# A change to a kernel

A Trainium2 kernel in raw Bass. Each change is traced through the code before it is run; then its result is given, and at the end why.

## The inputs

From the reference program:

~~~python
D_MODEL = 1024
BATCH = 1
SEQ = 1024
DEPTH = 1
DEC_BATCH = 8
DEC_SEQ = 8
PAST_LEN = 4096
PAGE_SIZE = 128
POOL_WINDOWS = (2, 4, 8, 16)
POOL_GROUPS = len(POOL_WINDOWS)
POOL_GROUP_DIM = D_MODEL // 8
POOL_DIM = POOL_GROUPS * POOL_GROUP_DIM
POOL_STATE = max(POOL_WINDOWS) - 1
N_HEADS = 8
QK_NOPE = 64
QK_ROPE = 32
QK_HEAD = QK_NOPE + QK_ROPE
V_HEAD = 64
Q_LORA = 384
KV_LORA = 256
ATTN_DIM = N_HEADS * V_HEAD
ROPE_THETA = 10000.0
SCALE = QK_HEAD ** -0.5
Q_BLOCK = 128
NEG = -1e30
N_BRANCH = 2
OFF_KV = Q_LORA
OFF_KR = OFF_KV + KV_LORA
OFF_POOL = OFF_KR + QK_ROPE
OFF_GATE = OFF_POOL + POOL_DIM
IN_COLS = OFF_GATE + N_BRANCH * D_MODEL
PEER_HEADS = 8
PEER_NKEYS = 128
PEER_EXPERTS = PEER_NKEYS * PEER_NKEYS
PEER_QDIM = 256
PEER_HALF = PEER_QDIM // 2
PEER_TOPK = 16
PEER_BLOCK = 128
EPS = 1e-6
kernel_name = 'pool_mla_peer_hybrid_step'
~~~

The reference program's inputs, by name, type and shape:

~~~text
x_prompt: float32 [1, 1024, 1024]
x_sample: float32 [8, 8, 1024]
cache_ckv: float32 [1, 320, 128, 256]
cache_krope: float32 [1, 320, 128, 32]
state_pool: float32 [1, 8, 15, 512]
page_table: int32 [8, 32]
norm1_w: float32 [1, 1024]
w_in: float32 [1, 1024, 3232]
q_lat_norm_w: float32 [1, 384]
w_q_up: float32 [1, 384, 8, 96]
kv_lat_norm_w: float32 [1, 256]
w_uk: float32 [1, 256, 8, 64]
w_uv: float32 [1, 256, 8, 64]
q_norm_w: float32 [1, 96]
k_norm_w: float32 [1, 96]
w_attn_br: float32 [1, 512, 1024]
pool_lin_w: float32 [1, 4, 128, 128]
pool_scale: float32 [1, 512]
w_pool_br: float32 [1, 512, 1024]
w_out: float32 [1, 1024, 1024]
norm2_w: float32 [1, 1024]
peer_w_q: float32 [1, 1024, 2048]
peer_keys: float32 [1, 8, 2, 128, 128]
peer_u: float32 [1, 16384, 1024]
peer_v: float32 [1, 16384, 1024]
~~~

## The kernel

This version passes the check below. Parts that the changes do not touch are left out, as marked.

~~~python
from contextlib import ExitStack
import concourse.bass as bass
from concourse import mybir
F32 = mybir.dt.float32
U32 = mybir.dt.uint32
I32 = mybir.dt.int32
ALU = mybir.AluOpType
ACT = mybir.ActivationFunctionType
AX = mybir.AxisListType.X
ds = bass.ds
D, SEQ, DB, DQ = 1024, 1024, 8, 8
P = 128
KD = D // P
NS = DB * DQ
TOK = SEQ + 2 * NS
NT = TOK // P
# ... lines 17 to 19 left out
H, DN, DR, DH = 8, 64, 32, 96
QL, KL = 384, 256
G, STATE = 4, 15
PAD = 16
PAGE, NPAGES, NPHYS = 128, 32, 320
GP = 4
GROUPS = NPAGES // GP
PGW = KL + 1 + DR
NK, TOPK = 128, 16
NEXP = NK * NK
ROUTES = PT * H + H // 2
NEG = -1e30
# ... lines 32 to 37 stand in the diff
        self.tensor = tensor
    def at(self, word, parts, *dims):
        n = 1
        for d in dims:
            n *= d
        v = self.tensor[0:parts, word:word + n]
        if len(dims) == 2:
# ... lines 45 to 48 left out
def wait_apart(eng, sem, value, met):
    value = eng.compute_val(value)
    eng.wait_ge(*met)
    eng.wait_ge(sem, value)
def one(ap):
    return ap.rearrange("p a b -> p (a b)")
def build(nc, I, O):
    with ExitStack() as ctx:
# ... lines 57 to 62 left out
        s_dram = nc.dram_tensor("key_scores", [P, NT * H, 2 * NK], F32, kind="Internal").ap()
        C = {}
# ... lines 65 to 111 left out
YALL = 0
# ... lines 113 to 115 left out
def project(env):
    nc, I, ar, C = env["nc"], env["I"], env["ar"], env["C"]
# ... lines 118 to 121 left out
    wuk = ar.at(w, P, 2, H * DN); w += 2 * H * DN
# ... lines 123 to 141 left out
    with ExitStack() as ctx:
        sem = env["early_sem"]
        ps = ctx.enter_context(nc.psum_tensor("ps_a", [P, 8, 512], F32))
        pj, ss, pa, pb = (ps[:, 2 * j:2 * j + 2, 0:NW] for j in range(4))
        loaded, x_in, xn_saved = sem("a_loaded"), sem("a_x_in"), sem("a_xn_saved")
# ... lines 147 to 154 left out
        def _(sp):
            sp.dma_start(env["const"][:, 0:CONST_COLS], I["consts"]).then_inc(loaded, 16)
            sp.dma_start(env["qk_norms"][:, :], I["qk_norms"]).then_inc(loaded, 16)
            sp.dma_start(wfront, I["w_front"]).then_inc(loaded, 16)
            sp.dma_start(wqup, I["w_q_up"]).then_inc(loaded, 16)
            sp.dma_start(wqsw, I["w_q_sw"]).then_inc(loaded, 16)
            sp.dma_start(wuk, I["w_uk"]).then_inc(loaded, 16)
            sp.wait_ge(loaded, 96)
# ... lines 163 to 176 left out
        def _(act):
            act.wait_ge(loaded, 96)
            with act.Fori(0, NN) as n:
                act.wait_ge(x_in, n * 16 + 16)
                for half in range(2):
                    act.wait_ge(sq_used, n * 4 + half)
                    nc.scalar.activation(sq[:, :, :], xt[:, 4 * half:4 * half + 4, :], ACT.Square).then_inc(sq_done, 1)
                act.wait_ge(sq_used, n * 4 + 2)
                act.wait_ge(unit_out, n * 16)
                nc.scalar.activation(rr[:, 0, :], ss[:, 0, :], ACT.Sqrt, bias=C["eps"], scale=1.0 / D).then_inc(std_done, 1)
                for j, (_, what, at) in enumerate(chunks):
# ... lines 188 to 190 left out
                    nc.scalar.activation(dst, pj[:, j % 2, :], ACT.Copy).then_inc(chunk_out, 1)
                    if j == 2:
                        nc.scalar.drain()
                        act.wait_ge(sq_used, n * 4 + 2)
                        nc.scalar.activation(sq[:, 0:3, :], qlat[:, :, :], ACT.Square).then_inc(sq_done, 1)
# ... lines 196 to 216 left out
                def unit_std(u):
# ... lines 218 to 222 left out
                    nc.scalar.activation(rr[0:DH, u % 2, :], ss[0:DH, u % 2, :], ACT.Sqrt, bias=C["eps"][0:DH],
                                         scale=1.0 / DH).then_inc(ustd_done, 1)
# ... lines 225 to 231 left out
        def _(pe):
            pe.wait_ge(loaded, 96)
            ones = C["ones"]
# ... lines 235 to 304 left out
        def _(dve):
            dve.wait_ge(loaded, 96)
            mul, add = ALU.mult, ALU.add
# ... lines 308 to 356 left out
def pool_and_values(env):
    nc, I, O, ar, C = (env[k] for k in ("nc", "I", "O", "ar", "C"))
# ... lines 359 to 371 left out
    with ExitStack() as ctx:
        sem = env["early_sem"]
        ps = ctx.enter_context(nc.psum_tensor("ps_b", [P, 8, 512], F32))
        loaded, stored, v_done, v_out = sem("b_loaded"), sem("b_stored"), sem("b_v_done"), sem("b_v_out")
# ... lines 376 to 403 left out
                nc.tensor.transpose(ps[:, 2, k * P:(k + 1) * P], cT[:, k, SEQ:TOK], C["ident"])
            nc.tensor.transpose(ps[:, 3, 0:DR], krT[64:96, SEQ:TOK], C["ident"][64:96, 64:96]).then_inc(rows_done, 1)
# ... lines 406 to 414 left out
        def _(act):
# ... lines 416 to 421 left out
            for g in range(G):
                for n in range(NZ):
                    i = g * NZ + n
                    act.wait_ge(lin_done, i + 1)
                    nc.scalar.activation(zl[:, g, n * NW:(n + 1) * NW], ps[:, 4 + i % 4, 0:NW], ACT.Copy,
                                         scale=C["pool_scale"][:, g:g + 1]).then_inc(zl_done, 1)
        @block.gpsimd
        def _(pool):
# ... lines 430 to 434 left out
            step = 0
            for g in range(G):
                src, ssrc = uP[:, g, 0:PAD + SEQ], us4[g]
# ... lines 438 to 466 left out
    nc, ar, C = env["nc"], env["ar"], env["C"]
# ... lines 468 to 483 left out
        q_copied, s_done, max_done, exp_done, t_done, t_out, pv_done, o_out = (
            sem("c_" + n) for n in ("q_copied", "s", "max", "exp", "t", "t_out", "pv", "o_out"))
# ... lines 486 to 510 left out
                        last = nc.tensor.transpose(PTp[:, j * P:(j + 1) * P], pr[:, i % 2, j * P:(j + 1) * P], C["ident"])
# ... lines 512 to 524 left out
                    last = nc.tensor.transpose(S[:, i % 2, k * P:(k + 1) * P], attn[:, i, k * P:(k + 1) * P], C["ident"])
# ... lines 526 to 554 left out
                def maxima(i):
                    dve.wait_ge(s_done, h * PT + i + 1)
                    W = (i + 1) * P
                    nc.vector.tensor_tensor(S[:, i % 2, W - P:W], S[:, i % 2, W - P:W], C["causal"], ALU.add)
                    nc.vector.drain()
                    nc.vector.tensor_reduce(out=negm[:, i % 2:i % 2 + 1], in_=S[:, i % 2, 0:W], axis=AX, op=ALU.max,
                                            negate=True).then_inc(max_done, 1)
# ... lines 562 to 569 left out
def sample_queries(env):
    nc, I, ar, C = env["nc"], env["I"], env["ar"], env["C"]
# ... lines 572 to 577 left out
    with ExitStack() as ctx:
        sem = lambda n: ctx.enter_context(nc.semaphore(n))
        ps = ctx.enter_context(nc.psum_tensor("ps_q", [P, 2, 512], F32))
        loaded, ql_done, ql_out, qr_done, shifted = (sem("q_" + n) for n in ("loaded", "ql", "ql_out", "qr", "shifted"))
# ... lines 582 to 616 left out
        self.tag, self.first, self.tiles, self.width, self.x_free = tag, first, tiles, width, x_free
        self.cols = tiles * P
        self.steps = self.cols // width
        self.attnT, self.zl = attnT, zl
        self.mixed, self.xn2T = ar.at(MT, P, KD, self.cols), ar.at(XN2T, P, KD, self.cols)
def merge(env, part):
# ... lines 623 to 632 left out
    with ExitStack() as ctx:
        sem = lambda n: ctx.enter_context(nc.semaphore("e_" + n + part.tag))
        ps = ctx.enter_context(nc.psum_tensor("ps_e" + part.tag, [P, 8, 512], F32))
# ... lines 636 to 686 left out
def residual(env, part):
    nc, I, ar, C = env["nc"], env["I"], env["ar"], env["C"]
    mixed, xn2T = part.mixed, part.xn2T
    yall, xn2 = ar.at(YALL, P, NT, D), ar.at(XN2, P, NT, D)
# ... lines 691 to 699 left out
    with ExitStack() as ctx:
        sem = lambda n: ctx.enter_context(nc.semaphore("f_" + n + part.tag))
        ps = ctx.enter_context(nc.psum_tensor("ps_f" + part.tag, [P, 8, 512], F32))
        loaded, x_in = sem("loaded"), [sem(f"x_in{s}") for s in range(2)]
        m_copied, h_done, h_out, std_done, xn_done, t_done, t_out = (
            sem(n) for n in ("m_copied", "h", "h_out", "std", "xn", "t", "t_out"))
        block = ctx.enter_context(nc.Block())
        def ahead(eng, get):
# ... lines 708 to 749 left out
                    last = nc.tensor.transpose(ps[:, 4 + k // 4, (k % 4) * P:(k % 4 + 1) * P], xn[:, k * P:(k + 1) * P], C["ident"])
# ... lines 751 to 791 left out
def peer_scores(env, part):
# ... lines 793 to 802 left out
    with ExitStack() as ctx:
        sem = lambda n: ctx.enter_context(nc.semaphore("g_" + n + part.tag))
# ... lines 805 to 810 left out
        def _(sp):
            def store(h):
                sp.wait_ge(k_out, h * 2 * N + 2 * N)
                if T == 1:
                    dst, src = by_head[:, 0, ds(h, 1), :].rearrange("p a c -> p (a c)"), out.rearrange("p t s k -> p (t s k)")
                else:
                    dst, src = by_head[:, :, ds(h, 1), :].rearrange("p t a c -> p t (a c)"), out.rearrange("p t s k -> p t (s k)")
                sp.dma_start(dst, src).then_inc(stored, 16)
# ... lines 819 to 844 left out
        def _(act):
            with act.Fori(0, H) as h:
                for i in range(2 * N):
                    act.wait_ge(q_done, h * 2 * N + i + 1)
                    act.wait_ge(k_done, h * 2 * N)
                    nc.scalar.activation(qb[i // N][:, (i % N) * W:(i % N + 1) * W], pq[:, i, 0:W], ACT.Copy).then_inc(q_out, 1)
# ... lines 851 to 858 left out
def sample_output(env):
# ... lines 860 to 862 left out
    with ExitStack() as ctx:
        sem = lambda n: ctx.enter_context(nc.semaphore("o_" + n))
        ps = ctx.enter_context(nc.psum_tensor("ps_uv", [P, 4, 512], F32))
        loaded, done = sem("loaded"), sem("done")
        block = ctx.enter_context(nc.Block())
        @block.sync
        def _(sp):
            sp.dma_start(wuv, I["w_uv"]).then_inc(loaded, 16)
        @block.tensor
        def _(pe):
            pe.wait_ge(loaded, 16)
# ... lines 874 to 884 left out
class Route:
    def __init__(self, env, w, sem, by_halves):
        self.by_halves, self.unit = by_halves, 32 if by_halves else 16
        self.nc, self.C, self.ids, self.gates, ar = env["nc"], env["C"], env["ids"], env["gates"], env["ar"]
        def take(*dims):
            nonlocal w
            n = 1
            for d in dims:
                n *= d
            w += n
            return ar.at(w - n, P, *dims)
# ... lines 896 to 903 left out
    def load(self, sp, c, r, src):
        sp.wait_ge(self.s_used, c)
        if self.by_halves:
            for rows, head in ((slice(0, NS), r), (slice(NS, P), r + H // 2)):
                sp.dma_start(self.s[rows].rearrange("p a b -> p (a b)"), one(src[rows, ds(head, 1), :])).then_inc(self.s_in, 16)
        else:
            sp.dma_start(self.s.rearrange("p a b -> p (a b)"), one(src[:, ds(r, 1), :])).then_inc(self.s_in, 16)
    def softmax(self, act, c):
        act.wait_ge(self.b_done, c + 1)
        act.wait_ge(self.done, c)
        self.nc.scalar.activation(self.ex, self.best, ACT.Exp, bias=self.negb, accum_out=self.sm).then_inc(self.e_done, 1)
    def top_eight(self, dve, c):
        v = self.nc.vector
        wait_apart(dve, self.s_in, c * self.unit + self.unit, (self.s_in, self.unit))
        for p in range(2):
            v.max(out=self.top[:, p, 0:8], in_=self.s[:, p, :])
        v.drain()
        for p in range(2):
            v.max_index(out=self.topi[:, p, 0:8], in_max=self.top[:, p, 0:8], in_values=self.s[:, p, :])
            v.match_replace(out=self.s2[:, p, :], in_to_replace=self.top[:, p, 0:8], in_values=self.s[:, p, :], imm_value=LOWEST)
        v.drain().then_inc(self.s_used, 1)
# ... lines 925 to 949 left out
    def experts(self, dve, c, r):
        v = self.nc.vector
        v.tensor_scalar(self.hilo[:, 0, :], self.pos, 4, None, ALU.logical_shift_right)
        v.tensor_scalar(self.hilo[:, 1, :], self.pos, TOPK - 1, None, ALU.bitwise_and)
        v.drain()
        v.tensor_copy(self.hilof, self.hilo)
        v.drain()
        v.tensor_tensor(self.hit, self.hilof.rearrange("p a b -> p (a b)").unsqueeze(2).to_broadcast([P, 2 * TOPK, TOPK]),
                        self.C["iota16"].unsqueeze(1).to_broadcast([P, 2 * TOPK, TOPK]), ALU.is_equal)
        v.drain()
        h4 = self.hit.rearrange("p (a b) c -> p a b c", a=2)
        v.tensor_tensor(h4, h4, self.topf.unsqueeze(2).to_broadcast([P, 2, TOPK, TOPK]), ALU.mult)
        v.drain()
        v.tensor_reduce(out=self.e2, in_=h4, axis=AX, op=ALU.add)
        v.drain()
        v.tensor_tensor(self.ef, self.e2[:, 0, :], self.e2[:, 1, :], ALU.add)
        v.drain()
        v.tensor_copy(self.ids[:, ds(r * TOPK, TOPK)], self.ef)
        dve.wait_ge(self.e_done, c + 1)
        v.reciprocal(self.sm, self.sm)
        v.drain()
        v.tensor_scalar(self.gates[:, ds(r * TOPK, TOPK)], self.ex, self.sm, None, ALU.mult)
# ... lines 972 to 978 stand in the diff
            nonlocal w
            n = 1
            for d in dims:
                n *= d
            w += n
# ... lines 984 to 991 stand in the diff
        self.diag, self.acc, self.lat = take(NS, NS), take(NS, KL + 1), take(NS, KL)
# ... lines 993 to 999 stand in the diff
         self.scaled, self.pm_done, self.pmT_done, self.m_done, self.corr_done, self.mb_done, self.shift_done, self.exp_done,
         self.pv_done, self.acc_out, self.lat_done, self.latT_done, self.latT_out) = (sem("d_" + n) for n in (
             "t_done", "t_out", "key", "s", "ksq", "ks", "kr_sq", "norm_in", "norm_root", "scaled", "pm", "pmT", "m", "corr",
             "mb", "sub", "exp", "pv", "acc_out", "lat", "latT", "latT_out"))
    def load_first(self, sp):
        sp.dma_start(self.env["table"][:, :], self.I["page_table"]).then_inc(self.loaded, 16)
        sp.dma_start(self.wuk, self.I["w_uk"]).then_inc(self.loaded, 16)
# ... lines 1007 to 1018 stand in the diff
                sp.dma_start(self.pages[:, j, cols], self.I[src][ds(page, 1)].rearrange("a p c -> (a p) c")).then_inc(self.page_in[j], 16)
    def clear(self):
        g = self.nc.gpsimd
        g.memset(self.new_page, 0.0)
        g.drain()
        g.memset(self.new_page[:, KL:KL + 1], 1.0)
# ... lines 1025 to 1042 stand in the diff
            pe.wait_ge(self.shift_done, gi)
        out = self.small_ps[:, j * NS:(j + 1) * NS]
        for k in range(2):
            t.matmul(out, self.cTp[:, j % 2, k * P:(k + 1) * P], self.qlat[:, k, ds(b * NS, NS)], start=k == 0, stop=False)
# ... lines 1047 to 1073 stand in the diff
        last.then_inc(self.latT_done, 1)
# ... lines 1075 to 1091 stand in the diff
    def correct(self, act, gi):
        act.wait_ge(self.m_done, gi + 1)
        self.nc.scalar.activation(self.corr, self.m, ACT.Exp, bias=self.negm).then_inc(self.corr_done, 1)
# ... lines 1095 to 1108 stand in the diff
            self.nc.scalar.activation(dst, self.acc_ps[:, 320 + k * NS:320 + (k + 1) * NS].rearrange("p (h q) -> p h q", h=H), ACT.Copy)
        self.nc.scalar.drain().then_inc(self.latT_out, 1)
    def start_batch(self):
        v = self.nc.vector
        v.memset(self.m, NEG)
        v.memset(self.acc, 0.0)
        v.drain()
    def key_norm(self, dve, j, at):
        dve.wait_ge(self.ksq_done, at + j + 1)
        self.nc.vector.tensor_reduce(out=self.ssn[:, j, :], in_=self.sqp[:, j % 2, :].rearrange("p (h d) -> p h d", h=H), axis=AX,
                                     op=ALU.add).then_inc(self.ks_done, 1)
    def norm_sum(self, dve, n, gi):
        v = self.nc.vector
        dve.wait_ge(self.kr_sq, gi + 1)
        v.tensor_reduce(out=self.sskr[:, 0:n], in_=self.krsq[:, 0:n, :], axis=AX, op=ALU.add)
# ... lines 1124 to 1130 stand in the diff
        v.drain()
        dve.wait_ge(self.s_done, at + n)
        rkb = self.rk[:, 0:n, :].rearrange("p a h -> p (a h)").unsqueeze(2).to_broadcast([P, n * H, DQ])
# ... lines 1134 to 1147 stand in the diff
        v.tensor_scalar(self.diag, self.C["ident"][0:NS, 0:NS], self.mnew, None, ALU.mult)
        v.tensor_scalar(self.negm, self.mnew, -1.0, None, ALU.mult)
        v.drain().then_inc(self.m_done, 1)
# ... lines 1151 to 1157 stand in the diff
        v.tensor_copy(self.m, self.mnew)
        dve.wait_ge(self.pv_done, gi + 1)
# ... lines 1160 to 1179 stand in the diff
    ids, gates, s_dram = env["ids"], env["gates"], env["s_dram"]
    w = XN2 + NT * D
    u_ring = ar.at(w, P, RING, D); w += RING * D
    v_ring = ar.at(w, P, RING, D); w += RING * D
    diag = ar.at(w, P, TOPK, P); w += TOPK * P
    xcur = ar.at(w, P, D); w += D
    uid = [ar.at(w + 8 * j, P, 8).bitcast(U32) for j in range(2)]; w += 16
    vid = [ar.at(w + 8 * j, P, 8).bitcast(U32) for j in range(2)]; w += 16
# ... lines 1188 to 1222 stand in the diff
        @block.sync
        def _(sp):
            if pg:
# ... lines 1226 to 1253 stand in the diff
        @block.gpsimd
        def _(pool):
            if pg:
                pg.clear()
            pool.wait_ge(rt.done, 1)
            for half in range(2):
                nc.gpsimd.tensor_copy(uid[half], ids[:, r0 * TOPK + half * 8:r0 * TOPK + half * 8 + 8]).then_inc(uid_set, 1)
                pool.wait_ge(uid_set, half + 1)
                for j in range(RING):
# ... lines 1263 to 1363 stand in the diff
        @block.vector
        def _(dve):
            v, fence = nc.vector, nc.vector.drain
            def dot(c, s):
                if s == 0:
                    dve.wait_ge(x_set, c + 1)
                dve.wait_ge(u_in[s % RING], (c * 2 + s // RING) * 16 + 16)
                v.tensor_tensor_reduce(out=u_ring[:, s % RING, :], in0=u_ring[:, s % RING, :], in1=xcur, scale=1.0, scalar=0.0,
                                       op0=ALU.mult, op1=ALU.add, accum_out=a[:, s:s + 1]).then_inc(u_used, 1)
            def weights(c):
                fence()
                v.tensor_tensor(a2, a, a, ALU.mult)
                fence()
                v.tensor_scalar(a2, a2, 0.044715, 1.0, ALU.mult, ALU.add)
                fence()
                v.tensor_tensor(th, a2, a, ALU.mult)
                fence().then_inc(act_in, 1)
                v.scalar_tensor_tensor(out=a2, in0=a, scalar=0.5, in1=gates[:, ds((c + r0) * TOPK, TOPK)], op0=ALU.mult, op1=ALU.mult)
                fence()
# ... lines 1383 to 1440 stand in the diff
_OUTS = {"y_prompt": (SEQ, D), "y_sample": (NS, D), "ckvT": (P, 2, TOK), "kropeT": (DR, TOK),
         "poolT": (P, G, STATE), "poolsT": (P, G, DB, STATE)}
def constants():
    import numpy as np
    ident = np.eye(P, dtype=np.float32)
    k, q = np.arange(P), np.arange(P)
    causal = np.where(k[None, :] <= q[:, None], 0.0, NEG)
    hq = np.arange(NS) % DQ
    page_mask = np.where((k[:, None] < DQ) & (k[:, None] <= hq[None, :]), 0.0, NEG)
# ... lines 1450 to 1452 left out
    half = DR // 2
# ... lines 1454 to 1458 left out
    return dict(ident=ident, causal=causal, page_mask=page_mask, iota16=np.tile(np.arange(TOPK), (P, 1)),
                invcnt=np.tile(inv.reshape(1, -1), (P, 1)), fold=ident[:, 0:NS] + ident[:, NS:P]), cos, sin
def kernel(**inp):
# ... lines 1462 to 1464 left out
    A = {k: np.asarray(v) for k, v in inp.items()}
# ... lines 1466 to 1485 left out
    keys = A["peer_keys"][0].reshape(2 * H, NK, P).transpose(0, 2, 1)
# ... lines 1487 to 1515 left out
~~~

## The check

Each version is built for the chip and then run in the instruction-level simulator with its race detector on. The run must end, and the outputs must be finite and agree with the reference within bounds. A version can fail by a data race, a semaphore race, a deadlock, NaN or inf, wrong values, a read of memory that it has not written, or a refusal by the build. The simulator fills memory that was never written with NaN and refuses most reads of bytes that still belong to an earlier tile.

## Change 1, to the kernel above

~~~diff
--- before.py
+++ after.py
@@ -32,6 +32,7 @@
 LOWEST = -3.0e38
 EPS = 1e-6
 RING = 8
+LEAD = 4
 W_FRONT = QL + KL + 4 * P + 2 * DR
 class Arena:
     def __init__(self, tensor):
@@ -972,7 +973,6 @@
         v.drain().then_inc(self.done, 1)
 class Pages:
     PPB = NPAGES + 1
-    GB = GROUPS + 1
     def __init__(self, env, w, sem, ps):
         self.nc, self.I, self.C, self.env, ar = env["nc"], env["I"], env["C"], env, env["ar"]
         def take(parts, *dims):
@@ -984,8 +984,8 @@
             return ar.at(w - n, parts, *dims)
         self.pages, self.new_page, self.wuk = take(P, GP, PGW), take(P, PGW), take(P, 2, 512)
         self.cTp, self.sqp = take(P, 2, KL + P), take(P, 2, 512)
-        self.krsq, self.sskr, self.ssn, self.rk = take(P, GP, DR), take(P, GP), take(P, GP, H), take(P, GP, H)
-        self.sc, self.pmax = take(P, GP, NS), take(P, NS)
+        self.krsq, self.sskr, self.ssn, self.rk = take(P, GP + 1, DR), take(P, GP + 1), take(P, GP + 1, H), take(P, GP + 1, H)
+        self.sc, self.pmax = take(P, GP + 1, NS), take(P, NS)
         self.prob = self.sc
         small = take(NS, 8)
         self.m, self.mnew, self.negm, self.corr, self.gmax, self.rl = (small[:, j:j + 1] for j in range(6))
@@ -993,7 +993,10 @@
         self.end = w
         self.qlat, self.qrope = ar.at(QLAT, P, 2, H * NS), ar.at(QROPE, P, H * NS)
         self.latT = ar.at(LATT, P, 2, H * NS)
-        self.tp, self.key, self.small_ps, self.acc_ps = ps[:, 0:2, :], ps[:, 2:4, :], ps[:, 4, :], ps[:, 5, :]
+        self.tp, self.key, self.small_ps, self.acc_ps = (ps[:, j, :] for j in range(4))
+        s0 = (GP + 1) * NS
+        self.maxT, self.spread = self.small_ps[0:NS, s0:s0 + P], self.small_ps[:, s0 + P:s0 + P + NS]
+        assert s0 + P + NS <= 512
         self.loaded, self.new_in, self.zeroed = sem("d_loaded"), sem("d_new_in"), sem("d_zeroed")
         self.page_in = [sem(f"d_page_in{j}") for j in range(GP)]
         (self.t_done, self.t_out, self.key_done, self.s_done, self.ksq_done, self.ks_done, self.kr_sq, self.norm_in, self.norm_root,
@@ -1007,12 +1010,12 @@
         sp.wait_ge(self.loaded, 32)
         sp.wait_ge(self.zeroed, 1)
     def load_new(self, sp, b):
-        sp.wait_ge(self.pv_done, b * self.GB)
+        sp.wait_ge(self.pv_done, b * GROUPS)
         rows = self.env["new_rows"]
         sp.dma_start(self.new_page[0:DQ, 0:KL], rows[ds(b * DQ, DQ), 0:KL]).then_inc(self.new_in, 16)
         sp.dma_start(self.new_page[0:DQ, KL + 1:PGW], rows[ds(b * DQ, DQ), KL:KL + DR]).then_inc(self.new_in, 16)
     def load_group(self, sp, b, g):
-        sp.wait_ge(self.pv_done, b * self.GB + g)
+        sp.wait_ge(self.pv_done, b * GROUPS + g)
         for j in range(GP):
             page = sp.value_load(self.env["table"][0:1, ds(b * NPAGES + g * GP + j, 1)], min_val=0, max_val=NPHYS - 1)
             for cols, src in ((slice(0, KL), "cache_ckv"), (slice(KL + 1, PGW), "cache_krope")):
@@ -1025,18 +1028,20 @@
         for j in range(GP):
             g.memset(self.pages[:, j, KL:KL + 1], 1.0)
         g.drain().then_inc(self.zeroed, 1)
-    def transposes(self, pe, src, j, at):
-        t = self.nc.tensor
-        pe.wait_ge(self.t_out, at + (j if j < 2 else j - 1))
+    def source(self, j):
+        return self.pages[:, j, :] if j < GP else self.new_page
+    def transposes(self, pe, j, at):
+        t, src = self.nc.tensor, self.source(j)
+        pe.wait_ge(self.t_out, at + j)
         for k in range(2):
-            t.transpose(self.tp[:, j % 2, k * P:(k + 1) * P], src[:, k * P:(k + 1) * P], self.C["ident"])
-        t.transpose(self.tp[0:DR, j % 2, KL:KL + P], src[:, KL + 1:PGW], self.C["ident"]).then_inc(self.t_done, 1)
+            t.transpose(self.tp[:, k * P:(k + 1) * P], src[:, k * P:(k + 1) * P], self.C["ident"])
+        t.transpose(self.tp[0:DR, KL:KL + P], src[:, KL + 1:PGW], self.C["ident"]).then_inc(self.t_done, 1)
     def keys(self, pe, j, at, gi, b):
         t = self.nc.tensor
         pe.wait_ge(self.t_out, at + j + 1)
-        pe.wait_ge(self.ksq_done, at + (j if j < 2 else j - 1))
+        pe.wait_ge(self.ksq_done, at + j)
         for k in range(2):
-            last = t.matmul(self.key[:, j % 2, :], self.cTp[:, j % 2, k * P:(k + 1) * P], self.wuk[:, k, :], start=k == 0, stop=k == 1)
+            last = t.matmul(self.key, self.cTp[:, j % 2, k * P:(k + 1) * P], self.wuk[:, k, :], start=k == 0, stop=k == 1)
         last.then_inc(self.key_done, 1)
         if j == 0:
             pe.wait_ge(self.scaled, gi)
@@ -1047,27 +1052,23 @@
         t.matmul(out, self.cTp[0:DR, j % 2, KL:KL + P], self.qrope[0:DR, ds(b * NS, NS)], start=False, stop=True).then_inc(self.s_done, 1)
     def maxima(self, pe, gi):
         wait_apart(pe, self.pm_done, gi + 1, (self.loaded, 32))
-        self.nc.tensor.transpose(self.small_ps[0:NS, 256:256 + P], self.pmax, self.C["ident"]).then_inc(self.pmT_done, 1)
+        self.nc.tensor.transpose(self.maxT, self.pmax, self.C["ident"]).then_inc(self.pmT_done, 1)
     def spread_maxima(self, pe, gi):
         pe.wait_ge(self.m_done, gi + 1)
-        self.nc.tensor.matmul(self.small_ps[:, 384:384 + NS], self.C["ones"][0:NS, :], self.diag, start=True, stop=True).then_inc(self.mb_done, 1)
-    def weigh(self, pe, srcs, gi):
+        self.nc.tensor.matmul(self.spread, self.C["ones"][0:NS, :], self.diag, start=True, stop=True).then_inc(self.mb_done, 1)
+    def weigh(self, pe, n, gi):
         pe.wait_ge(self.exp_done, gi + 1)
         pe.wait_ge(self.acc_out, gi)
-        for j, src in enumerate(srcs):
-            last = self.nc.tensor.matmul(self.acc_ps[0:NS, 0:KL + 1], self.prob[:, j, :], src[:, 0:KL + 1], start=j == 0, stop=j == len(srcs) - 1)
+        for j in range(n):
+            last = self.nc.tensor.matmul(self.acc_ps[0:NS, 0:KL + 1], self.prob[:, j, :], self.source(j)[:, 0:KL + 1], start=j == 0, stop=j == n - 1)
         last.then_inc(self.pv_done, 1)
-    def group_arrived(self, pe, b, g):
+    def group_arrived(self, pe, b, g, n):
         for j in range(GP):
             pe.wait_ge(self.page_in[j], (b * GROUPS + g) * 32 + 32)
-    def finish_pe(self, pe, b):
-        at, gi = b * self.PPB + NPAGES, b * self.GB + GROUPS
-        pe.wait_ge(self.new_in, b * 32 + 32)
-        self.transposes(pe, self.new_page, 0, at)
-        self.keys(pe, 0, at, gi, b)
-        self.maxima(pe, gi)
-        self.spread_maxima(pe, gi)
-        self.weigh(pe, [self.new_page], gi)
+        if n > GP:
+            pe.wait_ge(self.new_in, b * 32 + 32)
+    def result(self, pe, b):
+        wait_apart(pe, self.latT_out, b, (self.loaded, 32))
         wait_apart(pe, self.lat_done, b + 1, (self.loaded, 32))
         for k in range(2):
             last = self.nc.tensor.transpose(self.acc_ps[:, 320 + k * NS:320 + (k + 1) * NS], self.lat[:, k * P:(k + 1) * P], self.C["ident"][0:NS, 0:NS])
@@ -1075,17 +1076,20 @@
     def copy_page(self, act, j, at):
         s = self.nc.scalar
         act.wait_ge(self.t_done, at + j + 1)
-        act.wait_ge(self.s_done, at + (j if j < 2 else j - 1))
-        s.activation(self.cTp[:, j % 2, 0:KL], self.tp[:, j % 2, 0:KL], ACT.Copy)
-        s.activation(self.cTp[0:DR, j % 2, KL:], self.tp[0:DR, j % 2, KL:KL + P], ACT.Copy)
+        act.wait_ge(self.s_done, at + max(j - 1, 0))
+        s.activation(self.cTp[:, j % 2, 0:KL], self.tp[:, 0:KL], ACT.Copy)
+        s.activation(self.cTp[0:DR, j % 2, KL:], self.tp[0:DR, KL:KL + P], ACT.Copy)
         s.drain().then_inc(self.t_out, 1)
     def square(self, act, j, at):
         act.wait_ge(self.key_done, at + j + 1)
-        act.wait_ge(self.ks_done, at + (j if j < 2 else j - 1))
-        self.nc.scalar.activation(self.sqp[:, j % 2, :], self.key[:, j % 2, :], ACT.Square).then_inc(self.ksq_done, 1)
-    def square_rope(self, act, rope, n, gi):
+        act.wait_ge(self.ks_done, at + max(j - 1, 0))
+        self.nc.scalar.activation(self.sqp[:, j % 2, :], self.key, ACT.Square).then_inc(self.ksq_done, 1)
+    def square_rope(self, act, n, gi):
         act.wait_ge(self.norm_in, gi)
-        self.nc.scalar.activation(self.krsq[:, 0:n, :], rope, ACT.Square).then_inc(self.kr_sq, 1)
+        if n > GP:
+            self.nc.scalar.activation(self.krsq[:, GP, :], self.new_page[:, KL + 1:PGW], ACT.Square)
+        self.nc.scalar.activation(self.krsq[:, 0:GP, :], self.pages[:, :, KL + 1:PGW], ACT.Square)
+        self.nc.scalar.drain().then_inc(self.kr_sq, 1)
     def root(self, act, n, gi):
         act.wait_ge(self.norm_in, gi + 1)
         self.nc.scalar.activation(self.rk[:, 0:n, :], self.rk[:, 0:n, :], ACT.Sqrt, bias=self.C["eps"], scale=1.0 / DH).then_inc(self.norm_root, 1)
@@ -1095,14 +1099,7 @@
     def exponentials(self, act, n, gi):
         act.wait_ge(self.shift_done, gi + 1)
         self.nc.scalar.activation(self.prob[:, 0:n, :], self.sc[:, 0:n, :], ACT.Exp).then_inc(self.exp_done, 1)
-    def finish_act(self, act, b):
-        at, gi = b * self.PPB + NPAGES, b * self.GB + GROUPS
-        self.copy_page(act, 0, at)
-        self.square(act, 0, at)
-        self.square_rope(act, self.new_page[:, KL + 1:PGW].rearrange("p (a c) -> p a c", a=1), 1, gi)
-        self.root(act, 1, gi)
-        self.correct(act, gi)
-        self.exponentials(act, 1, gi)
+    def copy_result(self, act, b):
         act.wait_ge(self.latT_done, b + 1)
         for k in range(2):
             dst = self.latT[:, k, :].rearrange("p (h t) -> p h t", h=H)[:, :, ds(b * DQ, DQ)]
@@ -1124,7 +1121,7 @@
         v.drain()
         v.tensor_tensor(self.rk[:, 0:n, :], self.ssn[:, 0:n, :], self.sskr[:, 0:n].unsqueeze(2).to_broadcast([P, n, H]),
                         ALU.add).then_inc(self.norm_in, 1)
-    def scale(self, dve, n, at, gi, masked=False):
+    def scale(self, dve, n, at, gi):
         v = self.nc.vector
         dve.wait_ge(self.norm_root, gi + 1)
         v.reciprocal(self.rk[:, 0:n, :], self.rk[:, 0:n, :])
@@ -1134,14 +1131,14 @@
         v.tensor_tensor(self.sc[:, 0:n, :].rearrange("p a (h q) -> p (a h) q", h=H),
                         self.small_ps[:, 0:n * NS].rearrange("p (a q) -> p a q", q=DQ), rkb, ALU.mult).then_inc(self.scaled, 1)
         v.drain()
-        if masked:
-            v.tensor_tensor(self.sc[:, 0, :], self.sc[:, 0, :], self.C["page_mask"], ALU.add)
+        if n > GP:
+            v.tensor_tensor(self.sc[:, GP, :], self.sc[:, GP, :], self.C["page_mask"], ALU.add)
             v.drain()
         v.tensor_reduce(out=self.pmax, in_=self.sc[:, 0:n, :].rearrange("p a c -> p c a"), axis=AX, op=ALU.max).then_inc(self.pm_done, 1)
     def new_maximum(self, dve, gi):
         v = self.nc.vector
         dve.wait_ge(self.pmT_done, gi + 1)
-        v.tensor_reduce(out=self.gmax, in_=self.small_ps[0:NS, 256:256 + P], axis=AX, op=ALU.max)
+        v.tensor_reduce(out=self.gmax, in_=self.maxT, axis=AX, op=ALU.max)
         v.drain()
         v.tensor_tensor(self.mnew, self.m, self.gmax, ALU.max)
         v.drain()
@@ -1151,7 +1148,7 @@
     def subtract(self, dve, n, gi):
         dve.wait_ge(self.mb_done, gi + 1)
         self.nc.vector.tensor_tensor(self.sc[:, 0:n, :], self.sc[:, 0:n, :],
-                                     self.small_ps[:, 384:384 + NS].unsqueeze(1).to_broadcast([P, n, NS]), ALU.subtract).then_inc(self.shift_done, 1)
+                                     self.spread.unsqueeze(1).to_broadcast([P, n, NS]), ALU.subtract).then_inc(self.shift_done, 1)
     def accumulate(self, dve, gi):
         v = self.nc.vector
         dve.wait_ge(self.corr_done, gi + 1)
@@ -1160,20 +1157,14 @@
         v.scalar_tensor_tensor(out=self.acc, in0=self.acc, scalar=self.corr, in1=self.acc_ps[0:NS, 0:KL + 1], op0=ALU.mult,
                                op1=ALU.add).then_inc(self.acc_out, 1)
         v.drain()
-    def finish_dve(self, dve, b):
-        at, gi = b * self.PPB + NPAGES, b * self.GB + GROUPS
+    def divide(self, dve, b):
         v = self.nc.vector
-        self.key_norm(dve, 0, at)
-        self.norm_sum(dve, 1, gi)
-        self.scale(dve, 1, at, gi, masked=True)
-        self.new_maximum(dve, gi)
-        self.subtract(dve, 1, gi)
-        self.accumulate(dve, gi)
         v.reciprocal(self.rl, self.acc[:, KL:KL + 1])
         v.drain()
         dve.wait_ge(self.latT_done, b)
         v.tensor_scalar(self.lat, self.acc[:, 0:KL], self.rl, None, ALU.mult).then_inc(self.lat_done, 1)
         v.drain()
+        self.start_batch()
 def peer(env, tag, r0, nr, with_pages):
     nc, I, O, ar, C = (env[k] for k in ("nc", "I", "O", "ar", "C"))
     yall, xn2 = ar.at(YALL, P, NT, D), ar.at(XN2, P, NT, D)
@@ -1188,35 +1179,37 @@
     a, a2, th, wt = (ar.at(w + 16 * j, P, TOPK) for j in range(4)); w += 64
     with ExitStack() as ctx:
         sem = lambda n: ctx.enter_context(nc.semaphore(tag + n))
-        acc = ctx.enter_context(nc.psum_tensor("ps_acc" + tag, [P, 2, 512], F32))
-        ps = ctx.enter_context(nc.psum_tensor("ps_pages" + tag, [P, 6, 512], F32))
+        acc = ctx.enter_context(nc.psum_tensor("ps_acc" + tag, [P, 2, 2, 512], F32))
+        ps = ctx.enter_context(nc.psum_tensor("ps_pages" + tag, [P, 4, 512], F32))
         rt = Route(env, w, sem, not with_pages)
         pg = Pages(env, rt.end, sem, ps) if with_pages else None
         assert (pg or rt).end <= LATE, ((pg or rt).end, LATE)
-        PPB, GB = Pages.PPB, Pages.GB
+        PPB = Pages.PPB
         u_in, v_in = [sem(f"i_u_in{j}") for j in range(RING)], [sem(f"i_v_in{j}") for j in range(RING)]
         uid_set, vid_set, u_used, v_used = (sem("i_" + n) for n in ("uid", "vid", "u_used", "v_used"))
         x_set, act_in, tanh_done, w_done, diag_done, acc_out = (
             sem("i_" + n) for n in ("x_set", "act_in", "tanh", "w", "diag", "acc_out"))
         fold_done, fold_out, stored = sem("i_fold"), sem("i_fold_out"), sem("i_stored")
         block = ctx.enter_context(nc.Block())
-        def steps(eng, step, finish):
-            if with_pages:
-                with eng.Fori(0, DB - 1) as b:
-                    with eng.Fori(0, GROUPS) as g:
-                        step(b * GROUPS + g, b, g, True, True)
-                    finish(b)
-                b = DB - 1
-                with eng.Fori(0, GROUPS - 2) as g:
-                    step(g + b * GROUPS, b, g, True, True)
-                step(nr - 2, b, GROUPS - 2, True, False)
-                step(nr - 1, b, GROUPS - 1, False, False)
-                finish(b)
-            else:
-                with eng.Fori(0, nr - 2) as c:
-                    step(c, 0, 0, True, True)
-                step(nr - 2, 0, 0, True, False)
-                step(nr - 1, 0, 0, False, False)
+        def steps(eng, step):
+            if not with_pages:
+                for c in range(nr):
+                    step(c, 0, 0, c % 2, min(nr - 1 - c, 3))
+                return
+            with eng.Fori(0, DB - 1) as b:
+                with eng.Fori(0, GROUPS // 2 - 1) as gg:
+                    for par in range(2):
+                        step(b * GROUPS + gg * 2 + par, b, gg * 2 + par, par, 3)
+                for g in range(GROUPS - 2, GROUPS):
+                    step(b * GROUPS + g, b, g, g % 2, 3)
+            b = DB - 1
+            with eng.Fori(0, GROUPS // 2 - 2) as gg:
+                for par in range(2):
+                    step(gg * 2 + b * GROUPS + par, b, gg * 2 + par, par, 3)
+            for g in range(GROUPS - 4, GROUPS):
+                step(b * GROUPS + g, b, g, g % 2, min(GROUPS - 1 - g, 3))
+        def group_size(g):
+            return GP + (isinstance(g, int) and g == GROUPS - 1)
         def gather(ring, j, idx, table, done):
             nc.gpsimd.indirect_dma_start(out=ring[:, j, :], out_offset=None, in_=I[table],
                                          in_offset=bass.IndirectOffsetOnAxis(ap=idx, axis=0)).then_inc(done[j], 16)
@@ -1226,28 +1219,27 @@
                 pg.load_first(sp)
                 pg.load_new(sp, 0)
                 pg.load_group(sp, 0, 0)
-            for c in range(3):
+            for c in range(4):
                 rt.load(sp, c, r0 + c, s_dram)
             if pg:
                 with sp.Fori(0, GROUPS - 1) as g:
                     pg.load_group(sp, 0, g + 1)
-                    rt.load(sp, g + 3, r0 + g + 3, s_dram)
+                    rt.load(sp, g + 4, r0 + g + 4, s_dram)
                 with sp.Fori(1, DB - 1) as b:
                     pg.load_new(sp, b)
                     with sp.Fori(0, GROUPS) as g:
                         pg.load_group(sp, b, g)
-                        rt.load(sp, b * GROUPS + g + 2, r0 + b * GROUPS + g + 2, s_dram)
+                        rt.load(sp, b * GROUPS + g + 3, r0 + b * GROUPS + g + 3, s_dram)
                 pg.load_new(sp, DB - 1)
-                with sp.Fori(0, GROUPS - 2) as g:
+                with sp.Fori(0, GROUPS - 3) as g:
                     pg.load_group(sp, DB - 1, g)
-                    rt.load(sp, g + (DB - 1) * GROUPS + 2, g + r0 + (DB - 1) * GROUPS + 2, s_dram)
-                for g in range(GROUPS - 2, GROUPS):
+                    rt.load(sp, g + (DB - 1) * GROUPS + 3, g + r0 + (DB - 1) * GROUPS + 3, s_dram)
+                for g in range(GROUPS - 3, GROUPS):
                     pg.load_group(sp, DB - 1, g)
-                sp.wait_ge(acc_out, nr)
+                sp.wait_ge(acc_out, nr + 1)
                 sp.dma_start(O["y_prompt"].rearrange("(t p) d -> p t d", p=P), yall[:, 0:PT, :]).then_inc(stored, 16)
                 sp.wait_ge(stored, 16)
             else:
-                rt.load(sp, 3, r0 + 3, s_dram)
                 sp.wait_ge(fold_out, 1)
                 sp.dma_start(O["y_sample"], xcur[0:NS, :]).then_inc(stored, 16)
                 sp.wait_ge(stored, 16)
@@ -1263,101 +1255,103 @@
                     if half:
                         pool.wait_ge(u_used, j + 1)
                     gather(u_ring, j, uid[half][:, j:j + 1], "peer_u", u_in)
-            def step(c, more, first=False):
+            def step(c, more):
                 for half in range(2):
                     if more:
                         pool.wait_ge(u_used, c * 16 + half * 8 + 8)
                         pool.wait_ge(rt.done, c + 2)
                         nc.gpsimd.tensor_copy(uid[half], ids[:, ds((c + r0 + 1) * TOPK + half * 8, 8)]).then_inc(uid_set, 1)
                         pool.wait_ge(uid_set, c * 2 + half + 3)
-                    if half or not first:
-                        pool.wait_ge(v_used, c * 16 + half * 8 - 8)
+                    pool.wait_ge(v_used, c * 16 + half * 8 + 8)
                     nc.gpsimd.tensor_copy(vid[half], ids[:, ds((c + r0) * TOPK + half * 8, 8)]).then_inc(vid_set, 1)
                     pool.wait_ge(vid_set, c * 2 + half + 1)
                     for j in range(RING):
                         if more:
                             wait_apart(pool, u_used, c * 16 + half * 8 + 8 + j + 1, (uid_set, 1))
                             gather(u_ring, j, uid[half][:, j:j + 1], "peer_u", u_in)
-                        if half or not first:
-                            wait_apart(pool, v_used, c * 16 + half * 8 - 8 + j + 1, (vid_set, 1))
+                        wait_apart(pool, v_used, c * 16 + half * 8 + 8 + j + 1, (vid_set, 1))
                         gather(v_ring, j, vid[half][:, j:j + 1], "peer_v", v_in)
-            step(0, True, first=True)
-            with pool.Fori(1, nr - 1) as c:
+            with pool.Fori(0, nr - 1) as c:
                 step(c, True)
             step(nr - 1, False)
         @block.scalar
         def _(act):
-            def set_x(t):
-                nc.scalar.activation(xcur, t, ACT.Copy).then_inc(x_set, 1)
+            def set_x(c):
+                if not isinstance(c, int) or c:
+                    act.wait_ge(u_used, c * 16)
+                nc.scalar.activation(xcur, one(xn2[:, ds((c + r0) // H, 1), :]), ACT.Copy).then_inc(x_set, 1)
             def tanh(n):
                 act.wait_ge(act_in, n)
                 nc.scalar.activation(th, th, ACT.Tanh, scale=0.7978845608028654).then_inc(tanh_done, 1)
-            def step(c, b, g, more, ahead):
-                if more:
-                    act.wait_ge(u_used, c * 16 + 16)
-                    set_x(one(xn2[:, ds((c + r0 + 1) // H, 1), :]))
+            def step(c, b, g, par, left):
                 act.wait_ge(w_done, c + 1)
-                act.wait_ge(v_used, c * 16)
                 for s in range(TOPK):
+                    act.wait_ge(v_used, c * 16 + s + 1)
                     nc.scalar.activation(diag[:, s, :], C["ident"], ACT.Copy, scale=wt[:, s:s + 1]).then_inc(diag_done, 1)
                 if pg:
-                    at, gi = b * PPB + g * GP, b * GB + g
+                    at, gi, n = b * PPB + g * GP, b * GROUPS + g, group_size(g)
                     pg.copy_page(act, 0, at)
-                    for j in range(1, GP):
+                    for j in range(1, n):
                         pg.copy_page(act, j, at)
                         pg.square(act, j - 1, at)
-                    pg.square(act, GP - 1, at)
-                    pg.square_rope(act, pg.pages[:, :, KL + 1:PGW], GP, gi)
-                    pg.root(act, GP, gi)
-                if ahead:
-                    rt.softmax(act, c + 2)
-                if pg:
+                    pg.square(act, n - 1, at)
+                    pg.square_rope(act, n, gi)
+                    pg.root(act, n, gi)
                     pg.correct(act, gi)
-                    pg.exponentials(act, GP, gi)
-                if more:
+                    pg.exponentials(act, n, gi)
+                if left >= 1:
                     tanh(c + 2)
+                if left >= 2:
+                    set_x(c + 2)
+                if left >= 3:
+                    rt.softmax(act, c + 3)
+                if pg and n > GP:
+                    pg.copy_result(act, b)
             rt.softmax(act, 0)
-            set_x(xn2[:, r0 // H, :])
+            set_x(0)
             rt.softmax(act, 1)
+            rt.softmax(act, 2)
             tanh(1)
-            steps(act, step, lambda b: pg.finish_act(act, b))
+            set_x(1)
+            steps(act, step)
         @block.tensor
         def _(pe):
-            def add(c, s):
+            def add(c, s, par):
                 pe.wait_ge(diag_done, c * 16 + s + 1)
                 pe.wait_ge(v_in[s % RING], (c * 2 + s // RING) * 16 + 16)
                 for n in range(2):
-                    last = nc.tensor.matmul(acc[:, n, :], diag[:, s, :], v_ring[:, s % RING, n * 512:(n + 1) * 512],
+                    last = nc.tensor.matmul(acc[:, par, n, :], diag[:, s, :], v_ring[:, s % RING, n * 512:(n + 1) * 512],
                                             start=s == 0, stop=s == TOPK - 1)
                 last.then_inc(v_used, 1)
-            def step(c, b, g, more, ahead):
+            def step(c, b, g, par, left):
                 pe.wait_ge(acc_out, c)
                 if pg:
-                    at, gi = b * PPB + g * GP, b * GB + g
+                    at, gi, n = b * PPB + g * GP, b * GROUPS + g, group_size(g)
                 for s in range(TOPK):
-                    add(c, s)
+                    add(c, s, par)
                     if not pg:
                         continue
-                    if s == 3:
-                        pg.group_arrived(pe, b, g)
-                        pg.transposes(pe, pg.pages[:, 0, :], 0, at)
-                    if s in (4, 6, 7):
-                        j = {4: 1, 6: 2, 7: 3}[s]
-                        pg.transposes(pe, pg.pages[:, j, :], j, at)
-                        pg.keys(pe, j - 1, at, gi, b)
-                    if s == 8:
-                        pg.keys(pe, GP - 1, at, gi, b)
-                    if s == 11:
+                    if s == 2:
+                        pg.group_arrived(pe, b, g, n)
+                        pg.transposes(pe, 0, at)
+                    if 0 <= s - 3 < n:
+                        if s - 2 < n:
+                            pg.transposes(pe, s - 2, at)
+                        pg.keys(pe, s - 3, at, gi, b)
+                    if s == 9:
                         pg.maxima(pe, gi)
+                    if s == 10:
+                        pg.spread_maxima(pe, gi)
                     if s == 13:
-                        pg.spread_maxima(pe, gi)
-                if pg:
-                    pg.weigh(pe, [pg.pages[:, j, :] for j in range(GP)], gi)
+                        pg.weigh(pe, n, gi)
+                if pg and n > GP:
+                    pg.result(pe, b)
+            nc.tensor.drain().then_inc(v_used, 16)
             if pg:
                 pe.wait_ge(pg.loaded, 32)
-            steps(pe, step, lambda b: pg.finish_pe(pe, b))
+            steps(pe, step)
             if not with_pages:
-                pe.wait_ge(acc_out, nr)
+                pe.wait_ge(acc_out, nr + 1)
                 for n in range(2):
                     last = nc.tensor.matmul(ps[0:NS, n, :], C["fold"], yall[:, NT - 1, n * 512:(n + 1) * 512], start=True, stop=True)
                 last.then_inc(fold_done, 1)
@@ -1383,58 +1377,64 @@
                 dve.wait_ge(tanh_done, c + 1)
                 dve.wait_ge(diag_done, c * 16)
                 v.scalar_tensor_tensor(out=wt, in0=th, scalar=1.0, in1=a2, op0=ALU.add, op1=ALU.mult).then_inc(w_done, 1)
-            def collect(c):
-                dve.wait_ge(v_used, c * 16 + 16)
+            def collect(c, par):
+                dve.wait_ge(v_used, c * 16 + 32)
                 y = one(yall[:, ds((c + r0) // H, 1), :])
-                v.tensor_tensor(y, y, acc[:, :, :].rearrange("p a b -> p (a b)"), ALU.add).then_inc(acc_out, 1)
+                v.tensor_tensor(y, y, acc[:, par, :, :].rearrange("p a b -> p (a b)"), ALU.add).then_inc(acc_out, 1)
                 fence()
             def route(c):
                 rt.top_eight(dve, c)
                 rt.top_sixteen()
                 rt.pairs()
                 rt.experts(dve, c, c + r0)
-            def step(c, b, g, more, ahead):
+            def step(c, b, g, par, left):
                 if pg:
-                    at, gi = b * PPB + g * GP, b * GB + g
+                    at, gi, n = b * PPB + g * GP, b * GROUPS + g, group_size(g)
                 for s in range(TOPK):
-                    if more:
-                        dot(c + 1, s)
-                    if ahead:
-                        if s == 0:
-                            rt.top_eight(dve, c + 2)
+                    if s < TOPK - LEAD:
+                        if left >= 1:
+                            dot(c + 1, s + LEAD)
+                    else:
+                        if s == TOPK - LEAD and left >= 1:
+                            weights(c + 1)
+                        if left >= 2:
+                            dot(c + 2, s - (TOPK - LEAD))
+                    if left >= 3:
                         if s == 1:
+                            rt.top_eight(dve, c + 3)
+                        if s == 2:
                             rt.top_sixteen()
                         if s == 3:
                             rt.pairs()
+                        if s == 15:
+                            rt.experts(dve, c + 3, c + 3 + r0)
+                    if pg:
+                        if 0 <= s - 4 < n:
+                            pg.key_norm(dve, s - 4, at)
+                        if s == 3 + n:
+                            pg.norm_sum(dve, n, gi)
+                        if s == 8:
+                            pg.scale(dve, n, at, gi)
+                        if s == 10:
+                            pg.new_maximum(dve, gi)
                         if s == 11:
-                            rt.experts(dve, c + 2, c + 2 + r0)
-                    if pg:
-                        if s in (5, 6, 8, 9):
-                            pg.key_norm(dve, {5: 0, 6: 1, 8: 2, 9: 3}[s], at)
-                        if s == 9:
-                            pg.norm_sum(dve, GP, gi)
-                        if s == 10:
-                            pg.scale(dve, GP, at, gi)
-                        if s == 12:
-                            pg.new_maximum(dve, gi)
+                            pg.subtract(dve, n, gi)
                         if s == 14:
-                            pg.subtract(dve, GP, gi)
-                if more:
-                    weights(c + 1)
-                collect(c)
-                if pg:
-                    pg.accumulate(dve, gi)
-            route(0)
-            route(1)
+                            pg.accumulate(dve, gi)
+                            if n > GP:
+                                pg.divide(dve, b)
+                collect(c, par)
+            fence().then_inc(acc_out, 1)
+            if pg:
+                pg.start_batch()
+            for c in range(3):
+                route(c)
             for s in range(TOPK):
                 dot(0, s)
             weights(0)
-            if pg:
-                pg.start_batch()
-            def finish(b):
-                pg.finish_dve(dve, b)
-                pg.start_batch()
-            steps(dve, step, finish)
+            for s in range(LEAD):
+                dot(1, s)
+            steps(dve, step)
             if not with_pages:
                 dve.wait_ge(fold_done, 1)
                 v.tensor_copy(xcur[0:NS, :], ps[0:NS, 0:2, :].rearrange("p a b -> p (a b)")).then_inc(fold_out, 1)
~~~

### Trace

1. The hunks in order.
- `LEAD = 4` is added and `GB` removed.
- `krsq, sskr, ssn, rk, sc` grow from GP to GP + 1 entries.
- The page PSUM becomes four single banks: `tp` 0, `key` 1, `small_ps` 2, `acc_ps` 3, with `maxT` and `spread` named inside bank 2.
- `load_new` and `load_group` count `pv_done` by GROUPS.
- `transposes`, `keys`, `copy_page` and `square` get new waits for one-deep PSUM. The new page becomes the fifth page of group 7, so the `finish_*` functions become `result`, `copy_result` and `divide`.
- `acc` becomes [P,2,2,512].
- `steps` is unrolled by parity, with `left` in place of `more, ahead`.
- `sp` loads routes further ahead.
- `v_used` is preset by 16 and `acc_out` by 1.
- The vector loop leads by four dots, and `route` runs three ahead.

2. PSUM space and shapes. `acc` has 2·2·2 KiB = 4 banks and `ps` has 4, which makes 8 of 8. In bank 2, s0 = 5·64 = 320, `maxT` is 320..448 and `spread` is 448..512; the assert reads 512 <= 512. Bank 0 uses columns 0..384. Bank 3 uses 0..257 for `weigh` and 320..448 for the latent transposes. No matmul output crosses a bank.

3. SBUF. Growth is 32 + 1 + 8 + 8 + 64 = 113 words, 452 bytes. It is guarded by `assert (pg or rt).end <= LATE`, and the lines that set LATE are left out, so the total cannot be formed.

4. Can `v_used`, preset to 16, free something early? After `add(c,s)` it is 16 + 16c + s + 1.
- Scalar waits `c * 16 + s + 1` before `diag[:, s]`, which is exactly add(c−1,s); for c = 0 the drain meets it.
- Pool waits `c*16+half*8+8` before `vid[half]`: adds (c−1, up to 8·half+7), so the gathers with the old indices have landed.
- Ring slot j, half 0, waits 16c+8+j+1 = add(c−1,8+j); half 1 waits 16c+16+j+1 = add(c,j). Both are the slot's previous reader.
- `collect` waits 16c+32 = add(c,15).

The increments come from one engine, and add(0,0) needs a `diag` that itself needs the drain. The counts agree on first, middle and last trips.

5. The preset uses `.then_inc(v_used, 16)` on a compute drain. The Trainium skill's overview says compute semaphores go up by 1. It does not say that 16 is refused, nor do the printed lines show a builder check; a small doubt remains.

6. `acc` in two halves. `pe.wait_ge(acc_out, c)` with preset 1 means collect(c−2) at step c, the last reader of half c%2. `par` is gg·2+par's parity, and 8b is even, so it equals c%2. While the vector engine reads one half, TensorE writes the other two banks, so the PSUM page's bank rule is kept. The store waits nr + 1 = 65, which is the last collect; the fold in the sample run waits 5.

7. One-deep `tp` and `key`. transposes(j) waits t_out ≥ at+j, after the drain behind copy j−1. keys(j) waits ksq_done ≥ at+j, square j−1 done. `cTp[j % 2]` is rewritten after s_done ≥ at+max(j−1,0), so scores j−2 are finished. `sqp` is rewritten after ks_done ≥ at+j−1. For j = 0 and j = 1 all of the previous group is covered. Group 7: at = 33b+28, n = 5, and the next batch begins at 33(b+1). These hold.

8. Bank 2 in time. Scores of the next group wait `scaled` and, printed beside it, `shift_done`. The `maxT` transpose waits `pm_done`, which follows the score read and a drain. `spread` follows `m_done`, a drain after the `maxT` read. All TensorE/VectorE pairs are ordered.

9. Bank 3 at a batch end is the new overlap: can `copy_result` still be reading when the next `weigh` writes? That `weigh` waits exp_done gi+1, and those exponentials are behind `copy_result` and its drain on ScalarE's strict FIFO. `result` itself waits lat_done, after `accumulate` has read the bank. Ordered.

10. The fifth page's data. `new_page` is zeroed, then TensorE waits new_in b·32+32 in `group_arrived`; ScalarE's `square_rope` follows t_done from those transposes. `load_new(b)` waits pv_done 8b, after group 7 of batch b−1. Zero rows give rk = 1/sqrt(eps), finite, and `page_mask` adds NEG at entry GP. `ssn[4]` is written by key_norm(4) at s = 8, ahead of `norm_sum` and `scale` in that same trip. No unwritten entry is read.

11. `a` and `xcur` with the lead. dot(c+1,4..15) run at s = 0..11, weights(c+1) at 12, then dot(c+2,0..3). `weights` fences after its last read of `a`, so overwriting a[0..3] is safe. set_x(c+2) waits u_used (c+2)·16, every dot of c+1, and dot(c+2,0) waits x_set c+3. `wt` waits diag_done (c+1)·16. No stale value.

12. Deadlock at step c.
- The scalar order is diag, page work, tanh(c+2), set_x(c+2), softmax(c+3), copy_result. tanh sits behind exponentials, needing `subtract` at s = 11; weights(c+1) at s = 12 comes later on VectorE.
- `experts` at s = 15 needs softmax(c+3), fed by `pairs` at s = 3.
- Pool interleaves: dot(c+1,15) at s = 11 needs only add(c,6); dot(c+2,3) at s = 15 needs add(c,10), which is before spread_maxima, whose m_done comes at s = 10.
- weigh at PE s = 13 needs exp; accumulate is at s = 14; result follows s = 15, and copy_result comes after softmax.

No cycle appears.

13. Start and end. Three routes need softmax 0..2, issued before tanh(1). Gathers for c = 1 need rt.done 2, set in the prelude. dot(1,0..3) use half 0, whose v gathers are freed by the preset. Route loads are 0..3, 4..10, 11..58, 59..63, each once; load 8b+3 waits s_used 8b+3, given in step 8b−1. In the sample run range(4) gives `left` 3,2,1,0, so c+3 never exceeds 3.

14. Page buffers across groups. `sc`, shared with `prob`, is rewritten by the next scale after pv_done was waited in `accumulate`; `diag` after mb_done; `negm` and `m` after corr_done; `lat` after latT_done b. `start_batch` follows the drain after `lat` reads acc.

15. Weighing. No race, cycle or wrong index was found. What remains is the unseen LATE margin and the 16-step compute increment. The riskiest access is `copy_result` against the next `weigh` in bank 3, closed by `pe.wait_ge(self.exp_done, gi + 1)`. The forecast is that the version will pass.

Verdict before the run: it passes the check (chance of passing: 82 in 100).

### Result

The version passed the check.

## Why change 1 passed

A near version deadlocked:

~~~text
DeadlockException: Deadlock detected!
simulate(): machine quiescent with 6 timeline(s) still parked — deadlock:
  Core 0: DVE waits for ACT, ACT waits for DVE.
  The program has branches, so an instruction said to be still to come may never run.
  Core 0: DVE is stuck at I-7290 (EventSemaphore, just before kernel.py:1379): pi_tanh (Sem185) is 1 and must be >= 2. ACT I-4070 (Activation, kernel.py:1285) would add 1, but comes 2 instructions after I-4066, where ACT is stuck; 8 more instructions would add to it.
[cut]
~~~

From that version to this one:

~~~diff
--- before.py
+++ after.py
@@ -1339,7 +1339,7 @@
                             pg.transposes(pe, s - 2, at)
                         pg.keys(pe, s - 3, at, gi, b)
+                    if s == 9:
+                        pg.maxima(pe, gi)
                     if s == 10:
-                        pg.maxima(pe, gi)
-                    if s == 11:
                         pg.spread_maxima(pe, gi)
                     if s == 13:
@@ -1414,9 +1414,9 @@
                         if s == 3 + n:
                             pg.norm_sum(dve, n, gi)
-                        if s == 9:
+                        if s == 8:
                             pg.scale(dve, n, at, gi)
+                        if s == 10:
+                            pg.new_maximum(dve, gi)
                         if s == 11:
-                            pg.new_maximum(dve, gi)
-                        if s == 12:
                             pg.subtract(dve, n, gi)
                         if s == 14:
~~~

The easiest place to break is the new position of `weights(c+1)`. It used to follow the whole `s` loop; now it runs at s = 12, because `TOPK - LEAD` is 16 − 4. It waits `tanh_done, c + 1` with argument c + 1, so it needs `tanh(c + 2)`. On ScalarE that call stands behind `pg.exponentials(act, n, gi)`, which waits `shift_done, gi + 1`, raised only by `subtract`. The subtraction must therefore precede s = 12 in VectorE's program. `if s == 11:` with `pg.subtract(dve, n, gi)` does that; its feeder `new_maximum` is at s = 10.

The near version had `subtract` at s = 12, below `weights` in the same trip. Its message fits at c = 0: DVE at I-7290 needs `pi_tanh` >= 2 while it is 1, the prelude's `tanh(1)`. ACT I-4070 would add the second, but ACT is stuck at I-4066, two instructions earlier. The message cuts off before naming that wait; it is likely the one on `shift_done`, since `correct` was already served by `new_maximum` at s = 11. VectorE cannot reach the subtraction past its own wait, so neither engine moves.

The deciding rule, that an engine's stream does not pass a wait, comes from the code's order and the message; the ScalarE and VectorE queues are strict FIFO by a skill page.

The trace in hindsight. Step 12 decided it: "tanh sits behind exponentials, needing `subtract` at s = 11; weights(c+1) at s = 12 comes later", which is exactly the order the near version lacked. The recounts agree: 113 words or 452 bytes, 320 + 128 + 64 = 512, `at` = 33b + 28, route loads 0..3, 4..10, 11..58 and 59..63, and add(c,6) and add(c,10) as what the dots need.

Step 3 rested on the left-out LATE value and step 5 left open whether a compute increment of 16 is accepted. The pass settles both for the build and the simulator; a run on a chip is not run.

To carry over. When a wait is moved into the middle of an unrolled loop, follow the other engine's program order back from the increment it needs, and check that everything that engine must first get from the waiter is issued earlier in the waiter's own stream, line order within one trip included.
